# Reordering of the first modulation group's vector partial sums and tensor-engine reductions in the manually scheduled prologue

A Trainium2 kernel in Tile, reviewed for correctness before it was run.

## The reference

~~~python
import math
import jax, jax.numpy as jnp
from jax import lax
import numpy as np
D_MODEL = 1024
BATCH = 1
SEQ = 512
DEPTH = 1
HEAD_DIM = 64
SWA_HEADS = 8
SWA_KV_HEADS = 2
SWA_GROUP = SWA_HEADS // SWA_KV_HEADS
WINDOW = 128
DIFF_HEADS = 4
DIFF_VDIM = 2 * HEAD_DIM
BLOCK = 128
D_FF = 2816
CONV_WIDTH = 3
RMS_EPS = 1e-6
NEG_INF = -1e30
SWA_Q = SWA_HEADS * HEAD_DIM
SWA_KV = SWA_KV_HEADS * HEAD_DIM
DIFF_QK = DIFF_HEADS * 2 * HEAD_DIM
DIFF_V = DIFF_HEADS * DIFF_VDIM
IN_COLS = SWA_Q + 2 * SWA_KV + 2 * DIFF_QK + DIFF_V + 2 * D_MODEL
kernel_name = "hybrid_swa_sink_diffattn_alibi_convffn_adaln"
def _rmsnorm(x, g):
    xf = x.astype(jnp.float32)
    y = xf * lax.rsqrt(jnp.mean(xf * xf, axis=-1, keepdims=True) + RMS_EPS)
    return (y * g.astype(jnp.float32)).astype(x.dtype)
def _alibi_slopes(n):
    return jnp.array([2.0 ** (-8.0 * (i + 1) / n) for i in range(n)], dtype=jnp.float32)
def _sliding_window_attention(q, k, v, sinks, slopes):
    b, s, _, d = q.shape
    nb = s // BLOCK
    qb = q.reshape(b, nb, BLOCK, SWA_KV_HEADS, SWA_GROUP, d)
    def with_prev(t):
        tb = t.reshape(b, nb, BLOCK, SWA_KV_HEADS, d)
        prev = jnp.concatenate([jnp.zeros_like(tb[:, :1]), tb[:, :-1]], axis=1)
        return jnp.concatenate([prev, tb], axis=2)
    kb, vb = with_prev(k), with_prev(v)
    scores = jnp.einsum('bnqkgd,bnskd->bnkgqs', qb, kb).astype(jnp.float32) * (d ** -0.5)
    qi = jnp.arange(BLOCK)[:, None]
    kj = jnp.arange(2 * BLOCK)[None, :]
    delta = qi + BLOCK - kj
    key_pos = jnp.arange(nb)[:, None, None] * BLOCK - BLOCK + kj[None]
    valid = (delta >= 0) & (delta < WINDOW) & (key_pos >= 0)
    bias = -slopes[:, :, None, None] * delta.astype(jnp.float32)
    scores = jnp.where(valid[None, :, None, None], scores + bias, NEG_INF)
    sink = jnp.broadcast_to(sinks.astype(jnp.float32).reshape(SWA_KV_HEADS, SWA_GROUP, 1, 1),
                            scores.shape[:-1] + (1,))
    probs = jax.nn.softmax(jnp.concatenate([scores, sink], axis=-1), axis=-1)[..., :-1]
    out = jnp.einsum('bnkgqs,bnskd->bnqkgd', probs.astype(v.dtype), vb)
    return out.reshape(b, s, SWA_HEADS * d)
def _diff_attention(q, k, v, lam, lam_init, subln_g, slopes):
    b, s = q.shape[:2]
    nb = s // BLOCK
    qb = jnp.moveaxis(q.reshape(b, nb, BLOCK, DIFF_HEADS, 2, HEAD_DIM), 1, 0)
    key_pos = jnp.arange(s)
    scale = HEAD_DIM ** -0.5
    def block_fn(args):
        qblk, n = args
        scores = jnp.einsum('bqhmd,bshmd->bhmqs', qblk, k).astype(jnp.float32) * scale
        q_pos = n * BLOCK + jnp.arange(BLOCK)
        delta = q_pos[:, None] - key_pos[None, :]
        scores = scores - slopes[:, None, None, None] * delta.astype(jnp.float32)
        scores = jnp.where(delta >= 0, scores, NEG_INF)
        p = jax.nn.softmax(scores, axis=-1)
        a = p[:, :, 0] - lam * p[:, :, 1]
        return jnp.einsum('bhqs,bshe->bqhe', a.astype(v.dtype), v)
    out = lax.map(block_fn, (qb, jnp.arange(nb)))
    out = jnp.moveaxis(out, 0, 1).reshape(b, s, DIFF_HEADS, DIFF_VDIM)
    out = _rmsnorm(out, subln_g) * (1.0 - lam_init)
    return out.reshape(b, s, DIFF_V)
def _conv_ffn(h, w_up, conv_w, conv_b, w_down):
    u = h @ w_up
    a, g = jnp.split(u, 2, axis=-1)
    s = a.shape[1]
    ap = jnp.pad(a, ((0, 0), (CONV_WIDTH - 1, 0), (0, 0)))
    a = ap[:, 0:s] * conv_w[0] + ap[:, 1:s + 1] * conv_w[1] + ap[:, 2:s + 2] * conv_w[2] + conv_b
    return (jax.nn.gelu(a, approximate=False) * g) @ w_down
def setup_inputs(seed: int = 0) -> dict:
    key = jax.random.key(seed)
    ks = jax.random.split(key, 20)
    nrm = lambda k, shape, s: jax.random.normal(k, shape, jnp.float32) * s
    D = D_MODEL
    return {
        "x": nrm(ks[0], (BATCH, SEQ, D), 1.0),
        "c": nrm(ks[1], (BATCH, D), 1.0),
        "w_ada": nrm(ks[2], (DEPTH, D, 6 * D), 0.5 * D ** -0.5),
        "b_ada": nrm(ks[3], (DEPTH, 6 * D), 0.02),
        "norm1_g": 1.0 + nrm(ks[4], (DEPTH, D), 0.02),
        "w_in": nrm(ks[5], (DEPTH, D, IN_COLS), D ** -0.5),
        "swa_sinks": nrm(ks[6], (DEPTH, SWA_HEADS), 1.0),
        "diff_lambda": nrm(ks[7], (DEPTH, 4, HEAD_DIM), 0.1),
        "diff_subln_g": 1.0 + nrm(ks[8], (DEPTH, DIFF_VDIM), 0.02),
        "w_branch_swa": nrm(ks[9], (DEPTH, SWA_Q, D), SWA_Q ** -0.5),
        "w_branch_diff": nrm(ks[10], (DEPTH, DIFF_V, D), DIFF_V ** -0.5),
        "w_out": nrm(ks[11], (DEPTH, D, D), D ** -0.5),
        "norm2_g": 1.0 + nrm(ks[12], (DEPTH, D), 0.02),
        "w_up": nrm(ks[13], (DEPTH, D, 2 * D_FF), D ** -0.5),
        "conv_w": nrm(ks[14], (DEPTH, CONV_WIDTH, D_FF), CONV_WIDTH ** -0.5),
        "conv_b": nrm(ks[15], (DEPTH, D_FF), 0.02),
        "w_down": nrm(ks[16], (DEPTH, D_FF, D), D_FF ** -0.5),
        "final_g": 1.0 + nrm(ks[17], (D,), 0.02),
    }
def reference(x, c, w_ada, b_ada, norm1_g, w_in, swa_sinks, diff_lambda, diff_subln_g,
              w_branch_swa, w_branch_diff, w_out, norm2_g, w_up, conv_w, conv_b, w_down, final_g):
    b, s, _ = x.shape
    sizes = [SWA_Q, SWA_KV, SWA_KV, DIFF_QK, DIFF_QK, DIFF_V, D_MODEL, D_MODEL]
    points = [int(p) for p in np.cumsum(sizes)[:-1]]
    slopes_swa = _alibi_slopes(SWA_HEADS).reshape(SWA_KV_HEADS, SWA_GROUP)
    slopes_diff = _alibi_slopes(DIFF_HEADS)
    cs = jax.nn.silu(c)
    for l in range(DEPTH):
        mod = cs @ w_ada[l] + b_ada[l]
        shift1, scale1, gate1, shift2, scale2, gate2 = [m[:, None, :] for m in jnp.split(mod, 6, axis=-1)]
        h = _rmsnorm(x, norm1_g[l]) * (1.0 + scale1) + shift1
        proj = h @ w_in[l]
        qa, ka, va, qd, kd, vd, ga, gd = jnp.split(proj, points, axis=-1)
        out_a = _sliding_window_attention(
            qa.reshape(b, s, SWA_HEADS, HEAD_DIM),
            ka.reshape(b, s, SWA_KV_HEADS, HEAD_DIM),
            va.reshape(b, s, SWA_KV_HEADS, HEAD_DIM),
            swa_sinks[l], slopes_swa)
        lam_init = 0.8 - 0.6 * math.exp(-0.3 * l)
        lp = diff_lambda[l].astype(jnp.float32)
        lam = jnp.exp(jnp.sum(lp[0] * lp[1])) - jnp.exp(jnp.sum(lp[2] * lp[3])) + lam_init
        out_d = _diff_attention(
            qd.reshape(b, s, DIFF_HEADS, 2, HEAD_DIM),
            kd.reshape(b, s, DIFF_HEADS, 2, HEAD_DIM),
            vd.reshape(b, s, DIFF_HEADS, DIFF_VDIM),
            lam, lam_init, diff_subln_g[l], slopes_diff)
        merged = (jax.nn.sigmoid(ga) * (out_a @ w_branch_swa[l])
                  + jax.nn.sigmoid(gd) * (out_d @ w_branch_diff[l]))
        x = x + gate1 * (merged @ w_out[l])
        h2 = _rmsnorm(x, norm2_g[l]) * (1.0 + scale2) + shift2
        x = x + gate2 * _conv_ffn(h2, w_up[l], conv_w[l], conv_b[l], w_down[l])
    return _rmsnorm(x, final_g)
_drawn_inputs = setup_inputs
def setup_inputs(seed=0):
    import zlib
    import numpy as np
    out = dict(_drawn_inputs(seed))
    spreads = {}
    factors = {'norm1_g': 8.0,
     'swa_sinks': 100.505,
     'diff_lambda': 3.973,
     'diff_subln_g': 27.309,
     'norm2_g': 8.0,
     'conv_b': 22.233,
     'final_g': 24.826}
    for name, (base, spread) in spreads.items():
        noise = np.random.default_rng([zlib.crc32(name.encode()), seed]).standard_normal(out[name].shape)
        drawn = base * np.exp(spread * noise) if base else spread * noise
        out[name] = __import__('jax').numpy.asarray(drawn.astype(out[name].dtype))
    for name, factor in factors.items():
        out[name] = (out[name] * factor).astype(out[name].dtype)
    return out
~~~

## The kernel before

This version passed the check below.

Parts that the change does not touch are left out, as marked.

~~~python
from contextlib import ExitStack
import concourse.bass as bass
import concourse.tile as tile
from concourse import mybir
from concourse.masks import make_identity
from concourse._compat import with_exitstack
F32 = mybir.dt.float32
F32R = mybir.dt.float32r
AF = mybir.ActivationFunctionType
ALU = mybir.AluOpType
PSUM = bass.MemoryType.PSUM
P = 128
D = 1024
S = 512
KT = D // P
NT = S // P
DFF = 2816
FT = DFF // P
EPS = 1e-6
NEG = -1e30
LAM_INIT = 0.2
SWA_PAIRS = 4
DIFF_HEADS = 4
WB = 3
RAW = 6
ADA_AHEAD = 2
HP = 100000
ST = 6
HALVE_LAG = (10, 7, 6, 6, 6, 6, 6)
LAST_NORM = 8
ADA_EVERY = 8
ADA_EASY = 20
ROW_BEHIND = {0: -3, 4: -2}
ADA_START = 4
V_LAG = 13
M2_LAG = (54, 66)
STAT_LAG = 7
END_LAG = 3
TURN_LAG = 3
NORM_LAG = 16
SWA_FILL = (2, 2, 5, 2, 2, 2, 2, 3)
DIFF_FILL = (3, 2, 4, 2)
WARM_FIRST = 3
WARM_EARLY = 5
WARM = 8
COL_KA = 512
COL_VA = 640
COL_QD = 768
COL_KD = 1280
COL_VD = 1792
COL_GA = 2304
COL_GD = 3328
# ... lines 53 to 75 left out
):
# ... lines 77 to 79 left out
    def pool(name, bufs=1, space=None, stack=ctx):
        kw = {} if space is None else {"space": space}
        return stack.enter_context(tc.tile_pool(name=name, bufs=bufs, reuse_waits="tile", **kw))
# ... lines 83 to 86 left out
    def bank(tag, bufs, shape, name, dt=F32):
        return ps.tile(shape, dt, tag=tag, bufs=bufs, name=name)
# ... lines 89 to 96 left out
    def raw_tile(shape, name):
        return wp.tile(shape, F32, tag="raw", bufs=RAW, name=name)
    splits, settled, paced, drawn = [], [], [], []
    def split_pair(raw, shape, name):
        hi = wp.tile(shape, F32R, tag="whi", bufs=WB, name=name + "_h")
        lo = wp.tile(shape, F32R, tag="wlo", bufs=WB, name=name + "_l")
# ... lines 103 to 111 left out
    def mm3(o, lh, ll, rh, rl, start, stop):
        nc.tensor.matmul(o, lh, rh, start=start, stop=False)
        nc.tensor.matmul(o, lh, rl, start=False, stop=False)
        nc.tensor.matmul(o, ll, rh, start=False, stop=stop)
    def mm3_rows(groups):
        for a, b, start, stop in ((0, 0, True, False), (0, 1, False, False), (1, 0, False, True)):
            for o, lhs, rhs in groups:
                nc.tensor.matmul(o, lhs[a], rhs[b], start=start, stop=stop)
    ones = cpool.tile([P, P], F32, name="ones")
    nc.gpsimd.memset(ones, 1.0)
    ident = cpool.tile([P, P], F32, name="ident")
    make_identity(nc, ident)
    warm = cpool.tile([P, 1], F32, name="warm")
    nc.vector.memset(warm, 0.0)
    nc.scalar.activation(warm, warm, AF.Exp)
    mhalf = cpool.tile([P, 4], F32, name="mhalf")
    nc.gpsimd.memset(mhalf, -0.5)
    qsc = cpool.tile([P, 4], F32, name="qsc")
# ... lines 130 to 132 left out
    dsw = cpool.tile([P, 256], F32, name="dsw")
    nc.gpsimd.iota(dsw, [[1, 256]], base=-128, channel_multiplier=-1, allow_small_or_imprecise_dtypes=True)
    nc.gpsimd.affine_select(dsw, dsw, [[-1, 256]], ALU.is_ge, NEG, base=128, channel_multiplier=1)
    nc.gpsimd.affine_select(dsw, dsw, [[1, 256]], ALU.is_gt, NEG, base=0, channel_multiplier=-1)
    ddf = cpool.tile([P, 512], F32, name="ddf")
    nc.gpsimd.iota(ddf, [[1, 512]], base=-384, channel_multiplier=-1, allow_small_or_imprecise_dtypes=True)
    nc.gpsimd.affine_select(ddf, ddf, [[-1, 512]], ALU.is_ge, NEG, base=384, channel_multiplier=1)
    crow8 = cpool.tile([8, P], F32, name="crow8")
    nc.sync.dma_start(crow8, c.rearrange("o (a p) -> (o a) p", p=P))
    NR = 16 + 8 + 1
    rows = cpool.tile([NR, P], F32, name="rows")
# ... lines 144 to 146 left out
    crow = cpool.tile([88, P], F32, name="crow")
    sink = cpool.tile([P, 8], F32, name="sink")
    lamv = cpool.tile([P, 4, 64], F32, name="lamv")
    DONE = (0, 4, 2, 5, 1, 3)
    acc6 = {i: (fbank, sbank, vbank)[(0, 0, 1, 2, 1, 1)[i]](f"a{i}") for i in DONE}
    ones4 = ones.unsqueeze(1).to_broadcast([P, 4, P])
    def keep_warm(n):
        while n:
            m = min(n, 4)
            o = acc6[5].rearrange("p (a n) -> p a n", a=4)
            nc.tensor.matmul(o[:, :m], ones, ones4[:, :m], start=True, stop=True)
            n -= m
    def rstd_start(ssq, n, d, wpool, plus=None):
        ms = wpool.tile([P, n], F32, tag="rs_a", bufs=3, name="ms")
# ... lines 161 to 164 left out
        r0 = wpool.tile([P, n], F32, tag="rs_c", bufs=3, name="r0")
        nc.gpsimd.tensor_tensor(r0, ms, mhalf[:, :n], ALU.pow)
        return ms, r0
    def rstd_end(dst, ms, r0, n, wpool):
        t = wpool.tile([P, n], F32, tag="rs_b", bufs=3, name="rt")
# ... lines 170 to 177 left out
    hTA = big.tile([P, 2, 6, S], F32R, tag="hA", name="hTA")
    def parts_of(i, n):
        b = big.tile([P, 2, S], F32R, tag=f"h{n}B", name=f"hT{n}B")
# ... lines 181 to 184 left out
    xn = pp.tile([P, NT, D], F32, name="xn")
    adaw, w0 = {}, {}
    ALONE = 3
    def load_ada(k):
        if k % 3 == 2:
            aw = big.tile([P, 2, KT, P], F32, tag="out" + "hl"[k // 3], name=f"adaw{k}")
        else:
            aw = pp.tile([P, 2, KT, P], F32, tag="adaw", bufs=2, name=f"adaw{k}")
# ... lines 193 to 210 left out
            load_w0(k)
        nc.sync.dma_start(sink, swa_sinks[0].partition_broadcast(P))
        nc.sync.dma_start(
            lamv.rearrange("p a b -> p (a b)"), diff_lambda[0].rearrange("a b -> (a b)").partition_broadcast(P)
        )
        nc.sync.dma_start(crow[0:66, :], conv_w[0].rearrange("t (a p) -> (t a) p", p=P))
        nc.sync.dma_start(crow[66:88, :], conv_b[0].rearrange("(a p) -> a p", p=P))
    man = ExitStack()
    man.enter_context(tc.manual_schedule(engines={nc.vector.engine, nc.scalar.engine, nc.tensor.engine}))
    pc8 = tbank("pc8", (P, 8))
    keep_warm(WARM_FIRST)
    nc.tensor.transpose(pc8, crow8, ident[:8, :8])
    cs = cpool.tile([P, 8], F32, name="cs")
    nc.scalar.activation(cs, pc8, AF.Exp, scale=-1.0)
    nc.vector.tensor_scalar_add(cs, cs, 1.0)
    nc.vector.reciprocal(cs, cs)
    nc.vector.tensor_mul(cs, cs, pc8)
    pc = tbank("pc", (P, NR))
    keep_warm(WARM_EARLY)
    nc.tensor.transpose(pc, rows, ident[:NR, :NR])
    cols = cpool.tile([P, NR], F32, name="cols")
    nc.vector.tensor_copy(cols, pc)
    bsh, bsc1, n1g, sublnc = cols[:, 0:8], cols[:, 8:16], cols[:, 16:24], cols[:, 24:25]
    nc.vector.tensor_scalar_add(bsc1, bsc1, 1.0)
    nc.vector.tensor_scalar_mul(n1g, n1g, -0.5)
    nc.vector.tensor_scalar_mul(sublnc, sublnc, -0.5 * (1.0 - LAM_INIT))
    share = pp.tile([P, 96], F32, name="share")[:, 0:8]
    TURNED = 4
    ac, mods, wts = {}, {}, {}
    def ac_first(gi, b):
        a = pp.tile([P, 2, P], F32, tag=f"ac{b}", bufs=2, name=f"ac{gi}_{b}")
        aw = adaw[gi]
        if gi < ALONE and b:
            nc.vector.tensor_scalar_mul(a, aw[:, :, b], cs[:, b : b + 1])
        else:
            nc.scalar.activation(a, aw[:, :, b], AF.Copy, scale=cs[:, b : b + 1])
        ac.setdefault(gi, {})[b] = a
    def ac_ops(gi, low):
        aw = adaw[gi]
        if gi < ALONE:
            ac_first(gi, 1)
        order = (3, 2, 5, 4) if gi == 1 else (3, 5, 2, 7, 4, 6) if gi < ALONE else (3, 2, 5, 4, 7, 6)
        for n, kk in enumerate(order):
            if gi == 1 and n == 1:
                split_lo(0, 1)
            a = ac[gi][kk % 2]
            nc.vector.scalar_tensor_tensor(a, aw[:, :, kk], cs[:, kk : kk + 1], a, ALU.mult, ALU.add)
        nc.vector.tensor_add(ac[gi][0], ac[gi][0], ac[gi][1])
        low()
    def direct(pa, j, k, kks, start=True, stop=False):
        for kk in kks:
            nc.tensor.matmul(
                pa[:, j],
                adaw[k][:, j, kk],
                cs[:, kk : kk + 1].to_broadcast([P, P]),
                start=start and kk == kks[0],
                stop=stop and kk == kks[-1],
            )
    def early_mod(gi):
        pa = tbank(f"pa{gi}", (P, 2, P))
        direct(pa, 0, gi, (6, 7))
        return pa
    def reduce_mod(gi, early=None):
        pa = early or tbank(f"pa{gi}", (P, 2, P))
        if gi >= TURNED:
            nc.tensor.transpose(pa[:, 1], ac[gi][0][:, 1], ident)
        for j in range(1 if gi >= TURNED else 2):
            if early:
                if j:
                    direct(pa, 1, gi, (6, 7))
                nc.tensor.matmul(pa[:, j], ac[gi][0][:, j], ones, start=False, stop=True)
            else:
                nc.tensor.matmul(pa[:, j, 0:1], ac[gi][0][:, j], ones[:, 0:1], start=True, stop=True)
        return pa
    def finish_mod(k, pa):
        pa = pa if k == 0 else [pa[:, 0], pa[:, 1]]
        m = pp.tile([P, 16], F32, tag="mod", bufs=3, name=f"mod{k}")
        last = nc.vector.scalar_tensor_tensor(
            m[:, 0:1], pa[0][:, 0:1], bsc1[:, k : k + 1], n1g[:, k : k + 1], ALU.add, ALU.mult
        )
        if k >= TURNED:
            spread = pp.tile([P, P], F32, tag="spread", name=f"spread{k}")
            nc.scalar.activation(spread, pa[1], AF.Identity, bias=share[:, k : k + 1], accum_out=m[:, 1:2])
        elif k:
            nc.scalar.activation(m[:, 1:2], pa[1][:, 0:1], AF.Identity, bias=bsh[:, k : k + 1])
        else:
            nc.vector.tensor_add(m[:, 1:2], pa[1][:, 0:1], bsh[:, k : k + 1])
        mods[k] = m
        return last
    def w0_views(k):
        wh, wl = wts[k]
        return [
            a.rearrange(f, **n)
            for a, f, n in (
                (w0[k][:, 0:512], "p (a i d) -> p i a d", dict(a=2, i=4)),
                (wh[:, 0:512], "p (i a d) -> p i a d", dict(i=4, a=2)),
                (wl[:, 0:512], "p (i a d) -> p i a d", dict(i=4, a=2)),
            )
        ]
    def split_hi(k, part=None):
        if part != 1:
            pl, nb = (wp, WB) if k % 2 == 0 else (pp, 2)
            wh = pl.tile([P, 768], F32R, tag="whi", bufs=nb, name=f"w0h{k}")
            wl = pl.tile([P, 768], F32R, tag="wlo", bufs=nb, name=f"w0l{k}")
            wts[k] = (wh, wl)
            rq, wq, lq = w0_views(k)
            nc.scalar.copy(wq, rq)
        if part != 0:
            nc.scalar.copy(wts[k][0][:, 512:768], w0[k][:, 512:768])
    def split_lo(k, part):
        wh, wl = wts[k]
        if part == 0:
            rq, wq, lq = w0_views(k)
            nc.vector.tensor_tensor(lq, rq, wq.bitcast(F32), ALU.subtract)
        else:
            nc.vector.tensor_sub(wl[:, 512:768], w0[k][:, 512:768], wh[:, 512:768].bitcast(F32))
    hfs, pts = {}, {}
    def h_turn(k):
        pts[k] = tbank(f"xt{k}")
        for t in range(NT):
            nc.tensor.transpose(pts[k][:, t * P : (t + 1) * P], xn[:, t, k * P : (k + 1) * P], ident)
    def h_tile(k, between=None):
        hf = pp.tile([P, S], F32, tag="hf", bufs=2, name=f"hf{k}")
        for dst in (hTh[k], hf):
            nc.scalar.activation(dst, pts[k], AF.Identity, bias=mods[k][:, 1:2], scale=mods[k][:, 0:1])
            if dst is not hf and between is not None:
                between()
            if dst is not hf and k + 1 < ALONE:
                ac_first(k + 1, 0)
        hfs[k] = hf
    def h_low(k):
        nc.vector.tensor_sub(hTl[k], hfs[k], hTh[k].bitcast(F32))
    FIRST = (0, 2, 1, 3, 4, 5)
    def mm_k(k, part, some=DONE):
        wh, wl = wts[k]
        last = k == KT - 1
        if part == (2 if last else 1):
            return
        for i in some:
            for p in (1, 2) if last and part else (0, 1) if part == 0 and not last else (part,):
                lhs, rhs = ((wh, hTh), (wl, hTh), (wh, hTl))[p]
                nc.tensor.matmul(
                    acc6[i], lhs[:, i * P : (i + 1) * P], rhs[k], start=k == 0 and p == 0, stop=last and p == 2
                )
    keep_warm(WARM)
    rst = pp.tile([P, NT], F32, name="rst")
    half = [None] * NT
    def stat(t):
        sq = pp.tile([P, D], F32, tag="sq", bufs=1, name=f"sq{t}")
        ss = pp.tile([P, 1], F32, tag="ss", bufs=4, name=f"ss{t}")
        nc.scalar.activation(sq, xn[:, t], AF.Square, accum_out=ss)
        half[t] = rstd_start(ss, 1, D, pp)
    HEAD = 256
    def root(t):
        rstd_end(rst[:, t : t + 1], *half[t], 1, pp)
    def normalise(t):
        root(t)
        nc.vector.tensor_scalar_mul(xn[:, t, :HEAD], xn[:, t, :HEAD], rst[:, t : t + 1])
    def scale_head(t):
        nc.scalar.activation(xn[:, t, :HEAD], xn[:, t, :HEAD], AF.Copy, scale=rst[:, t : t + 1])
    pts[0] = tbank("xt0")
    def turn(t):
        nc.tensor.transpose(pts[0][:, t * P : (t + 1) * P], xn[:, t, 0:P], ident)
    def scale_x(t):
        nc.scalar.activation(xn[:, t, HEAD:], xn[:, t, HEAD:], AF.Copy, scale=rst[:, t : t + 1])
    pa0 = [tbank("pa0", (P, P)), acc6[4][:, :P]]
    a0 = [pp.tile([P, P], F32, name=f"a0_{j}") for j in range(2)]
    DIRECT = 5
    def add_a0(j, kks):
        for kk in kks:
            w, f = adaw[0][:, j, kk], cs[:, kk : kk + 1]
            if kk == DIRECT:
                nc.vector.tensor_scalar_mul(a0[j], w, f)
            else:
                nc.vector.scalar_tensor_tensor(a0[j], w, f, a0[j], ALU.mult, ALU.add)
    def direct0(j):
        for kk in range(DIRECT):
            nc.tensor.matmul(
                pa0[j], adaw[0][:, j, kk], cs[:, kk : kk + 1].to_broadcast([P, P]), start=kk == 0, stop=False
            )
    for t in range(NT):
        stat(t)
        if t in (1, 2):
            normalise(t - 1)
            turn(t - 1)
            keep_warm((4, 1)[t - 1])
    root(2)
    add_a0(0, range(DIRECT, DIRECT + 2))
    root(3)
    add_a0(0, range(DIRECT + 2, KT))
    add_a0(1, range(DIRECT, KT))
    scale_x(0)
    scale_head(2)
    scale_head(3)
    scale_x(1)
    direct0(0)
    turn(2)
    direct0(1)
    for j in range(2):
        nc.tensor.matmul(pa0[j], a0[j], ones, start=False, stop=True)
    turn(3)
    finish_mod(0, pa0)
    split_hi(0, 0)
    keep_warm(2)
    h_tile(0, lambda: split_hi(0, 1))
    split_lo(0, 0)
    for gi in range(KT):
        more = gi + 1 < KT
        if more:
            if gi == 0:
                scale_x(2)
                nc.gpsimd.tensor_scalar_mul(share, bsh, 1.0 / P)
            split_hi(gi + 1)
            if gi == 1:
                scale_x(3)
            ac_ops(gi + 1, lambda: h_low(gi))
        else:
            h_low(gi)
            lp = cpool.tile([P, 2, 64], F32, name="lp")
            ls = cpool.tile([P, 2], F32, name="ls")
            nlam = cpool.tile([P, 1], F32, name="nlam")
            nc.vector.tensor_mul(lp, lamv[:, 0:4:2], lamv[:, 1:4:2])
            nc.vector.reduce_sum(ls, lp, axis=mybir.AxisListType.X)
            nc.scalar.activation(ls, ls, AF.Exp)
            nsink = cpool.tile([P, 8], F32, name="nsink")
            nc.vector.tensor_scalar_mul(nsink, sink, -1.0)
            nc.vector.tensor_sub(nlam, ls[:, 1:2], ls[:, 0:1])
            nc.vector.tensor_scalar_add(nlam, nlam, -LAM_INIT)
        if gi == 0:
            h_turn(1)
        ahead = 5 if gi == 0 or TURNED <= gi + 1 < KT else 6
        mm_k(gi, 0, (DONE if gi else FIRST)[:ahead])
        mm_k(gi, 1)
        if more:
            if gi == 0:
                split_lo(1, 0)
            pa = reduce_mod(gi + 1, early_mod(1) if gi == 0 else None)
            if ahead < 6:
                if gi:
                    h_turn(gi + 1)
                mm_k(gi, 0, (DONE if gi else FIRST)[ahead:])
            if ALONE <= gi + 2 < KT:
                ac_first(gi + 2, 1)
                ac_first(gi + 2, 0)
            if ahead == 6:
                h_turn(gi + 1)
            last_mod = finish_mod(gi + 1, pa)
            if gi:
                split_lo(gi + 1, 0)
            split_lo(gi + 1, 1)
            h_tile(gi + 1)
        mm_k(gi, 2)
    man.close()
    p1.close()
    at = ExitStack()
    ap = pool("att", stack=at)
    qa = big.tile([P, 4, 2, S], F32R, tag="qa", name="qa")
    ka = big.tile([P, 2, S], F32R, tag="kvA", name="ka")
    va = big.tile([P, 4, P], F32, tag="kvB", name="va")
    outa = [big.tile([P, 4, S], F32R, tag=f"out{g}", name=f"outa{g}") for g in "hl"]
    def evac(hi, lo, src, scale=None):
        if scale is None:
            drawn.append(nc.scalar.copy(hi, src))
            return nc.vector.tensor_sub(lo, src, hi.bitcast(F32))
        else:
            drawn.append(nc.scalar.activation(hi, src, AF.Copy, scale=scale))
            return nc.vector.scalar_tensor_tensor(lo, src, scale, hi.bitcast(F32), ALU.mult, ALU.subtract)
    def evac_q(i):
        return evac(qa[:, i, 0], qa[:, i, 1], acc6[i], qsc[:, i : i + 1])
    evac_q(0)
    evac(ka[:, 0], ka[:, 1], acc6[4])
    evac_q(2)
    vT = ap.tile([P, S], F32, tag="tmp", bufs=2, name="vaT")
    nc.scalar.copy(vT, acc6[5])
    read_q1 = evac_q(1)
    def turn_va():
        pv = tbank("pva")
        for t in range(NT):
            nc.tensor.transpose(pv[:, t * P : (t + 1) * P], vT[:, t * P : (t + 1) * P], ident)
        nc.scalar.copy(va, pv.rearrange("p (t d) -> p t d", t=NT))
    pcv = tbank("pcv", (P, 88))
    nc.tensor.transpose(pcv, crow, ident[:88, :88])
    cv = cpool.tile([P, P], F32, name="cv")
    nc.vector.tensor_copy(cv[:, :88], pcv)
    def load_cols(src, col, name):
        r = raw_tile([P, KT, P], name)
        nc.sync.dma_start(r, src[:, col : col + P].rearrange("(a p) n -> p a n", p=P))
        return split_pair(r, [P, KT, P], name)
    def proj(o, wts, rh, rl, sl=slice(0, S)):
        wh, wl = wts
        for k in range(KT):
            mm3(o[:, sl], wh[:, k], wl[:, k], rh[:, k, sl], rl[:, k, sl], k == 0, k == KT - 1)
    man = ExitStack()
    man.enter_context(tc.manual_schedule(engines={nc.tensor.engine, nc.gpsimd.engine}))
    units, loaded, later, due = [], [], [], [0]
    current, tick = [], [0]
    def prefetch():
        while units and len(loaded) < 2:
            load, run = units.pop(0)
            loaded.append((load(), run))
    def fill(n):
        for _ in range(n):
            if not current:
                prefetch()
                if loaded and due[0]:
                    due[0] -= 1
                    wts, run = loaded.pop(0)
                    current.append(run(wts))
                    if tick[0]:
                        prefetch()
            if tick[0] == 7:
                prefetch()
            if current:
                try:
                    next(current[0])
                except StopIteration:
                    current.clear()
            for e in list(later):
                e[0] -= 1
                if e[0] <= 0:
                    later.remove(e)
                    e[1]()
            tick[0] += 1
            if tick[0] >= ADA_START and tick[0] % ADA_EVERY == 0:
                next(ada, None)
    beside = {"row": [], "sum": [], "end": [], "norm": [], "turn": []}
    def after(n, fn):
        later.append([n, fn])
    def flush(*kinds):
        for kind in kinds:
            while beside[kind]:
                beside[kind].pop(0)()
    def steps(o, wts, rhs, nk, k0=0, cl=slice(0, P)):
        wh, wl = wts
        for k in range(nk):
            mm3(o, wh[:, k, cl], wl[:, k, cl], rhs[0][k0 + k], rhs[1][k0 + k], k == 0, k == nk - 1)
            if k < nk - 1:
                yield
    hT = (hTh, hTl)
    class Pair:
        pass
    def swa_scores(i, blocks):
        if 0 in blocks:
            c = pairs[i] = Pair()
            c.mx, c.nm, c.lsum, c.es = (
                ap.tile([P, 2, NT], F32, tag=t, bufs=2, name=f"{t}{i}") for t in ("mx", "nm", "lsum", "es")
            )
            c.sb = [ap.tile([P, 2, P], F32, tag="st0", bufs=2, name=f"st{i}_0")]
            c.sb += [ap.tile([P, 2, 256], F32, tag="st", bufs=ST, name=f"st{i}_{n}") for n in range(1, NT)]
            c.pT = []
        c = pairs[i]
        sps = {
            (g, j): vbank(f"sw{i}_{g}_{j}").rearrange("p (a q) -> p a q", a=2)
            if len(blocks) == NT and (g, j) == (1, 1) else sbank(f"sw{i}_{g}_{j}", (P, 2, 256))
            for g in sorted({n // 2 for n in blocks}) for j in range(2)
        }
        for n in blocks:
            w = P if n == 0 else 2 * P
            k0 = max(0, n - 1) * P
            qs, ks = slice(n * P, (n + 1) * P), slice(k0, k0 + w)
            mm3_rows([
                (
                    sps[n // 2, j][:, n % 2, :w],
                    [qa[64 * j : 64 * j + 64, i, b, qs] for b in range(2)],
                    [ka[64 * j : 64 * j + 64, b, ks] for b in range(2)],
                )
                for j in range(2)
            ])
        for n in blocks:
            w = P if n == 0 else 2 * P
            if n == 2:
                c.first = c.last
            for j in range(2):
                with tc.high_priority(offset=HP):
                    c.last = nc.vector.tensor_tensor_reduce(
                        c.sb[n][:, j, :w], sps[n // 2, j][:, n % 2, :w], dsw[:, 256 - w : 256], 1.0, -3e38, ALU.add, ALU.max,
                        c.mx[:, j, n : n + 1],
                    )
    def swa_softmax(i):
        with tc.high_priority(offset=HP):
            c = pairs[i]
            for j in range(2):
# ... lines 593 to 608 left out
    def swa_transpose(i, j):
        c = pairs[i]
        pt = ap.tile([P, 1024], F32, tag="aTh" if j == 0 else "aTl", bufs=2, name=f"pT{i}_{j}")
# ... lines 612 to 635 left out
    def add_head(h):
        def q(wts):
            t = heads[h] = ap.tile([P, 6, S], F32R, tag="qkv", bufs=2, name=f"qkv{h}")
# ... lines 639 to 648 left out
        def v(wts):
# ... lines 650 to 652 left out
            vT = ap.tile([P, S], F32, tag="tmp", bufs=2, name=f"vT{h}")
# ... lines 654 to 667 left out
    AW = 384
    maxima = []
    def diff_scores(*ss):
# ... lines 671 to 690 left out
        for s, sps, w in ops:
            h, n = divmod(s, NT)
            mx = ap.tile([P, 2], F32, tag="dmx", bufs=3, name=f"dmx{h}_{n}")
            pm = []
            for m in range(2):
                st = ap.tile([P, w], F32, tag="st", bufs=ST, name=f"sd{h}_{n}_{m}")
# ... lines 697 to 702 left out
    def diff_softmax(*ss):
        with tc.high_priority(offset=HP):
# ... lines 705 to 707 left out
            for s in ss:
# ... lines 709 to 711 left out
                if n == 0:
                    sums[h] = ap.tile([P, 2, NT], F32, tag="dls", bufs=2, name=f"dls{h}")
# ... lines 714 to 727 left out
    def diff_transpose(s):
        h, n = divmod(s, NT)
        if n == 0:
            aTs[h] = [ap.tile([P, 1664], F32R, tag=g, bufs=2, name=f"{g}{h}") for g in ("aTh", "aTl")]
# ... lines 732 to 737 left out
    def diff_values(h):
# ... lines 739 to 747 left out
        sq = ap.tile([P, S], F32, tag="tmp", bufs=2, name=f"sq{h}")
        of = ap.tile([P, S], F32, tag="of", bufs=2, name=f"of{h}")
        nc.scalar.activation(sq, o, AF.Square)
        nc.scalar.activation(of, o, AF.Copy, scale=sublnc)
        row = ap.tile([P, P], F32, tag="ssrow", name=f"ssrow{h}")
        def add_rows():
            pr = tbank(f"psr{h}", (P, P))
            for g in range(4):
                gs = slice(32 * g, 32 * g + 32)
                nc.tensor.matmul(
                    pr[gs], ones[:, gs], sq[:, g * P : (g + 1) * P], start=True, stop=True, tile_position=(0, 32 * g)
                )
            with tc.high_priority(offset=HP):
# ... lines 761 to 765 left out
        def stats():
            pss = tbank(f"pss{h}", (P, P))
            nc.tensor.transpose(pss, row, ident)
            rs, r0, r2 = (ap.tile([P, NT], F32, tag=t, bufs=2, name=f"{t}{h}") for t in ("drs", "dr0", "dr2"))
# ... lines 770 to 802 left out
    def ada_rows():
# ... lines 804 to 808 left out
        for (idx, hf, k), job in zip(todo, todo[ADA_AHEAD:] + [None] * ADA_AHEAD):
# ... lines 810 to 812 left out
            if k == 0:
                if hf == 0:
                    whole = big.tile([P, 2, S], F32, tag=("arow", "g2b")[idx % 2], name=f"arow{idx}")
# ... lines 816 to 921 left out
    outd = [big.tile([P, 4, S], F32R, tag=f"kv{x}", name=f"outd{x}") for x in "AB"]
    ta = big.tile([P, KT, S], F32, tag="qa", name="ta")
# ... lines 924 to 965 left out
    def gpart(i, shape, name, dt=F32):
        return bp.tile(shape, dt, tag=f"gT{i}", name=name)
    mg = [[bp.tile([P, 2, S], F32R, tag="gx", bufs=5, name=f"mg{i}{b}") for b in "hl"] for i in range(2)]
    mg += [[bp.tile([P, 2, S], F32R, tag="gx", bufs=5, name="mg2h"), bp.tile([P, 2, S], F32R, tag="y", name="mg2l")]]
    mg += [[bp.tile([P, 2, S], F32R, tag="fgb", name="mg3h"), gpart(5, [P, 2, S], "mg3l", F32R)]]
# ... lines 971 to 992 left out
    m2 = bp.tile([40, P], F32, name="m2")
    c2 = bp.tile([P, P], F32, name="c2")[:, 0:40]
# ... lines 995 to 1025 left out
    TAIL = 3
# ... lines 1027 to 1033 left out
    x1 = big.tile([P, NT, D], F32, tag="qa", name="x1")
# ... lines 1035 to 1043 left out
    def load_rows(src, k, name, gate):
# ... lines 1045 to 1048 left out
        hi, lo = (wp.tile([P, D], F32R, tag=g, bufs=WB, name=f"{name}_{g}") for g in ("whi", "wlo"))
# ... lines 1050 to 1052 left out
    def tok_proj(acc, lh, ll, wts, nk, done, half_done=None):
        def step(k, t, hfs=(0, 1)):
# ... lines 1055 to 1057 left out
            for hf in hfs:
                sl = slice(hf * S, (hf + 1) * S)
                nc.tensor.matmul(acc[t][hf], a, wh[:, sl], start=k == 0, stop=False)
                nc.tensor.matmul(acc[t][hf], a, wl[:, sl], start=False, stop=False)
            for hf in hfs:
                sl = slice(hf * S, (hf + 1) * S)
                nc.tensor.matmul(acc[t][hf], b, wh[:, sl], start=False, stop=k == nk - 1)
        for k in range(nk - TAIL):
            for t in range(NT):
# ... lines 1067 to 1074 left out
    bhl = big.tile([P, 3, 4, 2, 256], F32R, tag="hA", name="bhl")
# ... lines 1076 to 1083 left out
    def add_and_stat(acc, dst, x, wpool, name):
        ss = []
        for hf in range(2):
            sl = slice(hf * S, (hf + 1) * S)
            nc.vector.tensor_add(dst[:, sl], x[:, sl], acc[hf])
            sq = wpool.tile([P, S], F32, tag="sq2", bufs=1, name=f"sq{name}{hf}")
            s1 = wpool.tile([P, 1], F32, tag="ss2", bufs=8, name=f"ss{name}{hf}")
# ... lines 1091 to 1094 left out
        rs = wpool.tile([P, 1], F32, tag="rs2", bufs=4, name=f"rs{name}")
        rstd_m2(rs, ss[1], 1, D, wpool, plus=ss[0])
        return rs
    NPR, H = FT // 2, S // 2
# ... lines 1099 to 1102 left out
    early_w = [
        big.tile([P, 2, 4, 256], F32R, tag=g, name=f"early{i}") for i, g in enumerate(("kvA", "kvB", "outh", "outl"))
    ]
    W, R = {}, {(1, f"a1{h + 1}"): wa1[:, h] for h in range(2)}
# ... lines 1107 to 1111 left out
    def gx4(name):
        return bp.tile([P, 4, 256], F32, tag="gx", bufs=5, name=name)
# ... lines 1114 to 1123 left out
    SRC = dict(p1="a11", m5="s1", m6="s1", p2="a12", m7="s3", p3="s1", p4="a22")
# ... lines 1125 to 1127 left out
    def cast_w(J, name):
        W[J, name] = [
            wp.tile([P, 4, 256], F32R, tag=g, bufs=WB, name=f"{name}_{J}_{g}") for g in ("whi", "wlo")
# ... lines 1131 to 1156 left out
    tt = [
        big.tile([P, 2, 4, 256], F32R, tag=g, name=f"t{i + 1}") for i, g in enumerate(("kvA", "kvB", "outh", "outl"))
    ]
    b11, b21 = (big.tile([P, 4, 256], F32, tag=f"h{g}B", name=f"braw{n}") for g, n in (("h", "11"), ("l", "21")))
# ... lines 1161 to 1164 left out
    T = dict(
# ... lines 1166 to 1169 left out
    LAST = NPR - 1
# ... lines 1171 to 1185 left out
    def mul_beside(J, name):
        wh, wl = W[J, name]
        i = 1 if name == "p2" else 2
        for u, bk in enumerate(pair(J, name)):
            cu = slice(u * P, (u + 1) * P)
            for k in range(4):
                nc.tensor.matmul(
                    bk, wh[:, k, cu], bhl[:, i, k].rearrange("p b n -> p (b n)"), start=False, stop=k == 3,
                    skip_group_check=True,
                )
                nc.tensor.matmul(bk[:, :H], wl[:, k, cu], bhl[:, i, k, 0], start=False, stop=k == 3, skip_group_check=True)
    def mul_slot(J, name, us=(0, 1)):
        if beside(J, name):
# ... lines 1199 to 1203 left out
        for u in us:
            cu = slice(u * P, (u + 1) * P)
            for k in range(4):
                for x, (w, b) in enumerate(((wh, bh_), (wh, bl_), (wl, bh_))):
                    nc.tensor.matmul(
                        o[u], w[:, k, cu], b[:, k], start=opens and k == 0 and x == 0, stop=k == 3 and x == 2,
                        skip_group_check=True,
                    )
    def conv_bias(J, u):
# ... lines 1213 to 1224 left out
    def behind(J, name):
        o = [] if name == "c22" else psum(J, name)
        g2 = g22[:, J % 2] if name in ("m5", "m7", "c22") else None
        if name == ("p1" if J < 2 else "m6" if J == LAST else "p2"):
            av[J] = big.tile([P, 2, S], F32, tag=("hhB", "hlB")[J % 2], name=f"a{J}")
# ... lines 1230 to 1262 left out
    def out_step(t, k, hfs=(0, 1)):
        wh, wl = wo[k]
        a, b = (m[k][:, t * P : (t + 1) * P] for m in (mgh, mgl))
        for hf in hfs:
            sl = slice(hf * S, (hf + 1) * S)
            nc.tensor.matmul(oacc[t][hf], a, wh[:, sl], start=k == 0, stop=False)
            nc.tensor.matmul(oacc[t][hf], a, wl[:, sl], start=False, stop=False)
        for hf in hfs:
            sl = slice(hf * S, (hf + 1) * S)
            nc.tensor.matmul(oacc[t][hf], b, wh[:, sl], start=False, stop=k == KT - 1)
    ssq, r2, xns = {}, {}, {}
    def add_x(t, hf):
        sl = slice(hf * S, (hf + 1) * S)
        nc.vector.tensor_add(x1[:, t, sl], x1[:, t, sl], oacc[t][hf])
    def square2(t, hfs=(0, 1)):
        for hf in hfs:
            sq = big.tile([P, S], F32, tag="sq2", name=f"sqo{t}{hf}")
            ssq[t, hf] = bp.tile([P, 1], F32, tag="ss2", bufs=8, name=f"sso{t}{hf}")
# ... lines 1281 to 1284 left out
    def norm_b(t):
        rs = bp.tile([P, 1], F32, tag="rs2", bufs=4, name=f"rso{t}")
# ... lines 1287 to 1294 left out
    def turn2(t, g):
# ... lines 1296 to 1301 left out
        return tp
    def mod_one(dst, tp, g, kk, on_vector=False):
        k = 2 * g + kk
        if on_vector:
# ... lines 1306 to 1310 left out
    def early(g, part):
# ... lines 1312 to 1315 left out
        elif part == "vec":
            mod_one(src, tps[g], g, 1, True)
        elif part == "hi":
            nc.scalar.copy(hi, src)
# ... lines 1320 to 1406 left out
    g2t = big.tile([P, 2, S], F32, tag="g2b", name="g2b")
    g2b = [g2t[:, hf] for hf in range(2)]
    fgb = bp.tile([P, D], F32, tag="fgb", name="fgbr")
    pairs2 = bp.tile([P, 2 * S], F32, tag="y", name="pairs2")
# ... lines 1411 to 1536 left out
    for i, (J, name) in enumerate(slots):
# ... lines 1538 to 1553 left out
        if i == 20:
            g2bias = bp.tile([P, D], F32, tag="gx", bufs=5, name="g2bias")
# ... lines 1556 to 1571 left out
    cbuf = [big.tile([P, 2048], F32, tag=g, name=f"chain_{g}") for g in ("kvA", "kvB", "outh", "outl")]
# ... lines 1573 to 1576 left out
    s24 = big.tile([P, 2, NPR, H], F32, tag="hA", name="s24")
    s2, s4 = s24[:, 0], s24[:, 1]
    second = {g: big.tile([P, 2, S], F32, tag=t, name=f"b22_{g}") for g, t in enumerate(("hhB", "hlB"))}
# ... lines 1580 to 1619 left out
    def square(t, hf):
        sq = big.tile([P, S], F32, tag="sq2", name=f"sqd{t}{hf}")
        s1 = bp.tile([P, 1], F32, tag="ss2", bufs=8, name=f"ssd{t}{hf}")
# ... lines 1623 to 1628 left out
    def stat_end(t):
        rs = bp.tile([P, 1], F32, tag="rs2", bufs=4, name=f"rsd{t}")
# ... lines 1631 to 1636 left out
    def after_pass(name):
        V = nc.vector
# ... lines 1639 to 1694 left out
    def last_square(u, sl=slice(0, S)):
        sq = big.tile([P, S], F32, tag="sq2", name=f"sqe{u}_{sl.start}")
        s1 = bp.tile([P, 1], F32, tag="ss2", bufs=8, name=f"sse{u}_{sl.start}")
# ... lines 1698 to 1702 left out
    def root(s1, plus):
        q = bp.tile([P, 1], F32, tag="rs2", bufs=4, name="root")
        nc.scalar.activation(q, s1, AF.Sqrt, bias=plus, scale=1.0 / D)
        return q
    def mean(s1, plus):
        ms = bp.tile([P, 1], F32, tag="rs_a", bufs=3, name="ms")
        nc.vector.scalar_tensor_tensor(ms, s1, 1.0 / D, plus, ALU.mult, ALU.add)
        return ms
    def inverse(q):
        r0 = bp.tile([P, 1], F32, tag="rs_c", bufs=3, name="r0")
# ... lines 1713 to 1722 left out
    def last_rows(todo):
# ... lines 1724 to 1751 left out
        rs0 = bp.tile([P, 1], F32, tag="rs2", bufs=4, name="rse0")
# ... lines 1753 to 1763 left out
        rs1 = bp.tile([P, 1], F32, tag="rs2", bufs=4, name="rse1")
# ... lines 1765 to 1771 left out
    def prepare(i, g):
# ... lines 1773 to 1775 left out
        wh = wp.tile([P, n, S], F32R, tag="whi", bufs=WB, name=f"{name}wh{g}")
        wl = wp.tile([P, n, S], F32R, tag="wlo", bufs=WB, name=f"{name}wl{g}")
        ax = bp.tile([P, 2, n, H], F32R, tag="gx", bufs=5, name=f"{name}a{g}")
# ... lines 1779 to 1785 left out
        ops[i, g] = ah, al, wh, wl
    def multiply(i, g, u, sl=slice(0, S), own=None, fresh=False):
        name, bank2 = passes[i][:2]
        ah, al, wh, wl = ops[i, g]
# ... lines 1790 to 1800 left out
    NG = len(grp)
    HOLD = 3
    EACH = {3: (0, 2, 2, 2, 1, 1), 4: (0, 0, 1, 1, 2, 2), 5: (0, 0, 2, 2, 2, 2), 6: (0, 0, 2, 2, 2, 2)}
# ... lines 1804 to 1824 left out
_INS = [
# ... lines 1826 to 1828 left out
_OUTS = [((1, 512, 1024), "float32")]
def kernel(**inputs):
    import numpy as _np
    import concourse.bacc as _bacc
    from concourse.bass_utils import run_bass_kernel_spmd as _run
    nc = _bacc.Bacc("TRN2", target_bir_lowering=False, num_devices=1, dynamic_dma_scratch_size=4096)
    arrays, args = {}, []
    for name in _INS:
        a = _np.ascontiguousarray(inputs[name])
        arrays[f"in_{name}_dram"] = a
        args.append(nc.dram_tensor(f"in_{name}_dram", a.shape, mybir.dt.from_np(a.dtype), kind="ExternalInput").ap())
    for i, (shape, dtype) in enumerate(_OUTS):
        dt = mybir.dt.from_np(_np.dtype(dtype))
        args.append(nc.dram_tensor(f"out_{i}_dram", shape, dt, kind="ExternalOutput").ap())
# ... lines 1843 to 1847 left out
~~~

## The change

The prologue computes shift and scale for feature tile 0 from `adaw[0]` and `cs`. Products 0 to 4 run as direct matmuls, products 5 to 7 are summed on the vector engine into `a0[j]`, and a matmul against `ones` adds that sum into `pa0[j]`. The change wraps the closing matmul in `sum0(j)` so that half 0 is closed right after `turn(2)`, without waiting for half 1's direct products. The vector work for half 1 is placed later, next to `finish_mod(0, pa0)`, which consumes the result.

~~~diff
--- before.py
+++ after.py
@@ -387,8 +387,10 @@
         for kk in range(DIRECT):
             nc.tensor.matmul(
                 pa0[j], adaw[0][:, j, kk], cs[:, kk : kk + 1].to_broadcast([P, P]), start=kk == 0, stop=False
             )
+    def sum0(j):
+        nc.tensor.matmul(pa0[j], a0[j], ones, start=False, stop=True)
     for t in range(NT):
         stat(t)
         if t in (1, 2):
             normalise(t - 1)
@@ -397,19 +399,19 @@
     root(2)
     add_a0(0, range(DIRECT, DIRECT + 2))
     root(3)
     add_a0(0, range(DIRECT + 2, KT))
-    add_a0(1, range(DIRECT, KT))
     scale_x(0)
     scale_head(2)
     scale_head(3)
     scale_x(1)
     direct0(0)
     turn(2)
+    sum0(0)
     direct0(1)
-    for j in range(2):
-        nc.tensor.matmul(pa0[j], a0[j], ones, start=False, stop=True)
+    sum0(1)
     turn(3)
+    add_a0(1, range(DIRECT, KT))
     finish_mod(0, pa0)
     split_hi(0, 0)
     keep_warm(2)
     h_tile(0, lambda: split_hi(0, 1))
~~~

## The check

The check is the build for the chip, then a run in the instruction-level simulator with its race detector on. The run must end, and the outputs must be finite and agree with the reference within bounds. The ways it can end:

A. it passes
B. a data race: two accesses to the same memory (SBUF, PSUM or DRAM) that nothing orders, a PSUM bank conflict among them
C. a semaphore race: a wait that different increments can meet, or an increment or clear that is not ordered with a wait and can change what the wait sees
D. deadlock or hang: instructions wait on each other for ever, whether the build finds the cycle, the simulator stops, or the run times out
E. NaN or inf turns up in an output or on the way
F. wrong values: finite, but they differ from the reference by more than the check allows
G. a read of memory that was never written or still holds another tile's data, or an access out of bounds
H. the build refuses the kernel: no space, an operand or instruction that the hardware rules do not allow, or a check of the builder such as low-precision accumulation
I. the chip stops the program with an error

## The review, before the run

**Order of issue after the change.** The code reads `add_a0(0, …5,6)`, `root(3)`, `add_a0(0, …7)`, four scalar-engine scalings, `direct0(0)`, `turn(2)`, `sum0(0)`, `direct0(1)`, `sum0(1)`, `turn(3)`, `add_a0(1, range(DIRECT, KT))`, `finish_mod(0, pa0)`.

**`a0[0]`.** Both `add_a0(0, …)` calls precede `sum0(0)`. Column 5 initialises through `if kk == DIRECT: tensor_scalar_mul`, and columns 6 and 7 accumulate. The matmul therefore has a traced read-after-write on the last of the three. Safe.

**`a0[1]`, the place that deserves the least trust.**
- Its only writer is `add_a0(1, range(DIRECT, KT))`. Its only reader is `sum0(1)`, that is `nc.tensor.matmul(pa0[1], a0[1], ones, start=False, stop=True)`, apart from the accumulation inside `add_a0`.
- The tile comes from `a0 = [pp.tile([P, P], F32, name=f"a0_{j}") for j in range(2)]`. Nothing shown memsets it, and every accumulation into it is inside `add_a0`.
- Before the change, `add_a0(1, …)` stood ahead of the matmul. Now the matmul is traced first.
- Tile derives dependencies from access history in program order. At the matmul, `a0[1]` has no earlier write, so no read-after-write edge exists. The later `tensor_scalar_mul` gets a write-after-read edge on the matmul, which fixes the wrong order.
- `tc.manual_schedule` covers the vector, scalar and tensor engines, but it is that write-after-read edge that means no reordering can rescue it. Fixing each engine's own stream also creates no wait from TensorE to a later vector write.
- The vector stream itself does not change: between `add_a0(0, …)` and `finish_mod` only scalar and tensor instructions lie. The move gains nothing on VectorE and only reverses the cross-engine dependency.

**How it shows.** A tile gets its slot at its first write, and this read precedes any write. Either the build rejects a read of a tile without contents, or the simulator meets never-written bytes (NaN fill) or bytes belonging to an earlier tile. If it ran on, NaN would enter `pa0[1]`. `finish_mod` would put it into `m[:, 1:2]` through `tensor_add(m[:, 1:2], pa[1][:, 0:1], bsh…)`. `h_tile(0)` would then use it as the bias for all of `hTh[0]`, and every projection would be lost. The first event is the read itself. A slot wait that never resolves is a smaller possibility.

**PSUM groups.** `pa0[0]` is in the `pa0` bank and `pa0[1]` is `acc6[4][:, :P]`, obtained separately. Closing group 0 before opening group 1 does not touch the other group. In each group `start=kk == 0` opens and `sum0` closes with `start=False, stop=True`. The Trainium skill's "PSUM — Partial Sum Buffer" says an opening matmul clears written-bits only in its own bank. Safe.

**`acc6[4]` reuse.** `mm_k(0, 0, …)` reopens it with `start=k == 0 and p == 0` after `finish_mod(0)` has read it, as before. Safe.

**`turn(2)` and `turn(3)`.** They write the `xt0` bank, and their inputs come from `scale_head(2)` and `scale_head(3)`, issued earlier. Unchanged.

**`keep_warm`.** It writes `acc6[5]`, which is not involved here.

**Semaphores.** All waits are generated, and none is written by hand in this region. The read and the late write are ordered by the write-after-read edge, so a race report is unlikely.

**Shapes and space.** The matmul operands are unchanged, with no new tile or bank. A generic hardware-rule refusal is unlikely, though a builder check on an unwritten tile could be labelled that way.

**Numerics.** Had the order been right, the same products would be summed into the same groups.

Chances: A 2%, B 2%, C 1%, D 8%, E 13%, F 3%, G 62%, H 8%, I 1%.

Forecast: G

## The result

The version read memory that it had not written, or went out of bounds.

~~~text
RuntimeError: Attempt to read data for sbuf tensor a0_1_208 (id: 43) accessed memory that's uninitialized
~~~

## The repair

A later version passed the same check. Against the failing version:

~~~diff
--- before.py
+++ after.py
@@ -394,29 +394,29 @@
         stat(t)
         if t in (1, 2):
             normalise(t - 1)
             turn(t - 1)
             keep_warm((4, 1)[t - 1])
     root(2)
     add_a0(0, range(DIRECT, DIRECT + 2))
     root(3)
     add_a0(0, range(DIRECT + 2, KT))
+    add_a0(1, range(DIRECT, KT))
     scale_x(0)
     scale_head(2)
     scale_head(3)
     scale_x(1)
     direct0(0)
     turn(2)
     sum0(0)
     direct0(1)
     sum0(1)
     turn(3)
-    add_a0(1, range(DIRECT, KT))
     finish_mod(0, pa0)
     split_hi(0, 0)
     keep_warm(2)
     h_tile(0, lambda: split_hi(0, 1))
     split_lo(0, 0)
     for gi in range(KT):
         more = gi + 1 < KT
         if more:
             if gi == 0:
~~~

## Which parts matter

Each of these was run through the same check:

- only the part of the repair at lines 403 to 403 (from `scale_x(0)`) of the failing version: passed the check
- only the part of the repair at lines 413 to 413 (from `add_a0(1, range(DIRECT, KT))`) of the failing version: was refused by the build ("  line 1844, in kernel: with tile.TileContext(nc) as tc:")

## Why

**The fault.** `a0[1]` has one writer, `add_a0(1, range(DIRECT, KT))`, and, apart from the accumulation inside that call, one reader, the matmul in `sum0(1)`: `nc.tensor.matmul(pa0[j], a0[j], ones, start=False, stop=True)`. The change moved the writer below the reader, so the code now issues `direct0(1)`, `sum0(1)`, `turn(3)`, `add_a0(1, range(DIRECT, KT))`, `finish_mod(0, pa0)`.

Dependencies come from the order in which the code issues instructions. When the matmul of `sum0(1)` was recorded, `a0[1]` had no earlier write, so there was nothing for it to wait on. The three vector instructions that fill the tile, for `kk` 5, 6 and 7, came afterwards and could at most be held behind that read. `tc.manual_schedule` lists the tensor and vector engines, and nothing shown would swap the two back.

**From there to the message.** `a0` is allocated as `pp.tile([P, P], F32, name=f"a0_{j}")`. The tool names "sbuf tensor a0_1_208", which is the tile for `j` = 1, and says the read met memory that is "uninitialized". No line shown fills `a0[1]` except `add_a0(1, …)`. The run stopped at the read, before a NaN could travel on through `pa0[1]` into `m[:, 1:2]`, the shift for feature tile 0.

**The rest of the change.** `sum0(0)` stands after both `add_a0(0, …)` calls, so its read was ordered. The new `sum0` helper, the early closing of half 0 and the split of the old `for j in range(2)` loop all remain in the repaired version, which passes. They have nothing to do with the fault.

**The repair, part by part.** The repair has two parts.

- Inserting `add_a0(1, range(DIRECT, KT))` before `scale_x(0)` gives the matmul a write to depend on. Run alone, with the late call still in place, it passed. This is the cure, and it restores the real order of data, so it does more than quiet a check. In that run the late call recomputes the same sum after the matmul has read it. `tensor_scalar_mul` at `kk == DIRECT` overwrites the tile, and no later reader appears in the code shown. The race detector was on and did not object, so the late write was ordered after the read.
- Deleting the late call does not cure anything. Run alone, it leaves `a0[1]` with no writer at all, and the build refused it at "with tile.TileContext(nc) as tc:". That is consistent with a tile receiving its slot at its first write. With the insertion in place, the deletion only drops three redundant vector instructions.

The insertion and the deletion together form the move back to the old place. In the code shown, only scalar-engine and tensor-engine work stands between the two places, so the order on the vector engine is the same in both versions. The late placement bought the vector engine nothing there.

**What is not settled.** The text of the build's refusal beyond its traceback line is not shown, so the exact complaint is inferred. How the build gave the matmul an address for a tile first written later is not shown either. Whether the output would have been NaN had the read been allowed was not run.

## On a chip

By the code, it would do harm: the matmul would add whatever bytes lie at the tile's address into `pa0[1]`, and `finish_mod` would turn that into the shift used as bias for all of feature tile 0, with no wait to prevent it. This rests on the code's order; no chip run is shown, and nothing shown says what those SBUF bytes would hold.

## The review in hindsight

The review named the fault and chose the right letter. The deciding step was to list writer and reader of `a0[1]` and compare their places: "Its only writer is `add_a0(1, range(DIRECT, KT))`. Its only reader is `sum0(1)`", followed by "At the matmul, `a0[1]` has no earlier write, so no read-after-write edge exists."

It also closed the usual escape by noting that the write-after-read edge means no reordering can rescue it. It left open whether the build or the simulator would object first. The runs answer that: a late write lets the build finish and the simulator refuses the read, while no write at all is refused by the build. Its statement that the late write is ordered behind the read agrees with the passing run that kept both calls.

## What to carry to other kernels

When a change moves a producer or wraps a consumer in a helper, list each tile's writes and reads in the order the code issues them, across engines. Automatic dependencies order a read only behind writes already issued, so a later producer cannot feed an earlier reader. A build that finishes is no proof: here a late write was enough for the build, and it was the simulated read that failed.
